# A change to a kernel

A Trainium2 kernel in raw Bass. Each change is traced through the code before it is run; then its result is given, and at the end why.

## The inputs

From the reference program:

~~~python
D_MODEL = 1024
BATCH = 1
SEQ = 512
DEPTH = 2
D_MIX = D_MODEL
HG_HEADS = 4
HG_DK = 128
HG_DV = 128
HG_W = HG_HEADS * HG_DV
HG_CHUNK = 64
NSA_HEADS = 8
NSA_KV_HEADS = 2
NSA_DH = 64
NSA_G = NSA_HEADS // NSA_KV_HEADS
NSA_W = NSA_HEADS * NSA_DH
KV_W = NSA_KV_HEADS * NSA_DH
CMP_BLOCK = 32
CMP_STRIDE = 16
CMP_HIDDEN = 128
SLC_BLOCK = 64
SLC_TOPK = 16
SLC_Q_BLOCK = 64
WINDOW = 512
Q_BLOCK = 128
FORCE_SCORE = 1e4
ROPE_THETA = 500000.0
ROPE_DIM = NSA_DH // 4
PLE_DIM = 256
RMS_EPS = 1e-6
IN_SPLITS = (HG_W,) * 5 + (NSA_W,) + (KV_W,) * 6 + (3 * NSA_HEADS, NSA_W)
IN_COLS = 5 * HG_W + NSA_W + 6 * KV_W + 3 * NSA_HEADS + NSA_W
MEM_LEN = 256
CONV_WIDTH = 256
CONV_K = 3
RET_HEADS = 4
RET_QK_DIM = 64
RET_V_DIM = 128
RET_CHUNK = 128
RET_QK = RET_HEADS * RET_QK_DIM
RET_V = RET_HEADS * RET_V_DIM
ROPE_BASE = 10000.0
SG_GROUPS = 4
SG_GROUP_DIM = 64
SG_WIDTH = SG_GROUPS * SG_GROUP_DIM
SG_CHUNK = 128
N_BRANCH = 3
XA_HEADS = 4
XA_HEAD_DIM = D_MODEL // XA_HEADS
def setup_inputs(seed=0):
    out = dict(first_inputs(seed))
    for name, value in second_inputs(seed + 1).items():
        if name != "x":
            out[name + "_2"] = value
    return out
def setup_inputs(seed=0):
    import zlib
    import numpy as np
    out = dict(_drawn_inputs(seed))
    spreads = {}
    factors = {'hgrn_onorm_g': 3.812,
     'nsa_qnorm_g': 8.0,
     'nsa_knorm_g': 8.0,
     'cmp_pe': 4.693,
     'ple_norm_g': 4.327,
     'ret_gn_2': 7.25,
     'sg_ln_2': 8.0,
     'norm_xa_2': 8.0,
     'norm_mem_2': 8.0,
     'norm_ffn_2': 2.951,
     'final_norm_2': 2.854}
    for name, (base, spread) in spreads.items():
        noise = np.random.default_rng([zlib.crc32(name.encode()), seed]).standard_normal(out[name].shape)
        drawn = base * np.exp(spread * noise) if base else spread * noise
        out[name] = __import__('jax').numpy.asarray(drawn.astype(out[name].dtype))
    for name, factor in factors.items():
        out[name] = (out[name] * factor).astype(out[name].dtype)
    return out
~~~

## The kernel

This version passes the check below. Parts that the changes do not touch are left out, as marked.

~~~python
from contextlib import ExitStack
import numpy as np
import concourse.bass as bass
from concourse import mybir
F32 = mybir.dt.float32
F32R = mybir.dt.float32r
BF16 = mybir.dt.bfloat16
U8 = mybir.dt.uint8
ALU = mybir.AluOpType
ACT = mybir.ActivationFunctionType
AX = mybir.AxisListType.X
P = 128
DEPTH = 2
D = 1024
T = 512
# ... lines 16 to 20 left out
HG = 4
LEVELS = 7
KV_LEVEL = LEVELS - 2
NH, NKV, DH = 8, 2, 64
NG = NH // NKV
NCMP = (T - 32) // 16 + 1
# ... lines 27 to 29 left out
MT = MEM // P
RH, RK, RV = 4, 64, 128
SGG = 4
XH, XD = 4, 256
# ... lines 34 to 75 left out
def tm_chunks(w, c0, cols, tiles=KD, step=2, k0=0):
# ... lines 77 to 79 left out
        self.sem, self.before, self.per = sem, before, per
        self.made = self.seen = 0
    def up(self):
        self.made += 1
        return self.sem, 1
# ... lines 85 to 91 left out
class Groups:
    def __init__(self, steps, groups_of, banks, filled, emptied):
        self.place, used, turn = {}, [0] * 8, {}
        for step in steps:
# ... lines 96 to 102 left out
    def ps(self, name):
        return self.banks[self.place[name][0]]
    def free(self, name, l):
        b, n = self.place[name]
        return self.e[b].at(l, n)
    def full(self, name):
        return self.f[self.place[name][0]].up()
    def filled(self, name, l):
        b, n = self.place[name]
        return self.f[b].at(l, n + 1)
    def empty(self, name):
        return self.e[self.place[name][0]].up()
    def evacuated(self, name, l):
        b, n = self.place[name]
        return self.e[b].at(l, n + 1)
# ... lines 118 to 121 left out
    for i, step in enumerate(main[first:]):
# ... lines 123 to 139 left out
def attention_steps():
# ... lines 141 to 144 left out
        after = [("c_val", qt, g), ("y_part", qt, g)] if br == 1 and kt == qt else []
# ... lines 146 to 149 left out
    while t < len(TURNS):
# ... lines 151 to 163 left out
        slot += [("recip", i) for i in weigh]
        for _ in range(2):
            if j < len(ROWS) and (j < P_ROWS or t > TURNS.index((ROWS[j - P_ROWS][0], UNITS[ROWS[j - P_ROWS][0]][0]))):
# ... lines 167 to 169 left out
                slot += [("score", j)]
# ... lines 171 to 180 left out
    assert j == len(ROWS)
    return out, [product(t) for t in range(len(TURNS) - TURN_LEAD, len(TURNS))]
FILL = [("w_out", 0, HG, 256 * c, 256) for c in range(2)]
def place(steps, at, more, ahead=False):
    i = steps.index(at) + (not ahead)
    steps[i:i] = more
def steps_one():
    main = (tm("v", "w_in", 1024, 512) + tm("go", "w_in", 1536, 512) + tm("z", "w_in", 2048, 512)
# ... lines 189 to 201 left out
    s = low[:2] + [("turn_high", "mix")] + low[2:] + hq[:3] + [("sums", "mix")] + hq[3:] + [("rows", "mix")]
    hf = fm("hf", "w_in", 512, HG)
    early, late = ([(f"forget_{x}", hh) for hh in range(HG)] for x in ("early", "late"))
    s += hf[:2] + early[:1] + hf[2:3] + early[1:2] + late[:1] + hf[3:] + early[2:3] + late[1:2]
    s += main[:1] + early[3:] + late[2:3] + main[1:2] + late[3:]
    s += merged_in(main[2:], side, 2)
    kc, nz = tm("kc", "w_in", 3072, 256, step=4), tm("nz", "w_in", 3864, 512)
# ... lines 209 to 223 stand in the diff
    place(main, ("value", 35), [("fill_add", 2)])
    place(main, ("value", 36), [("fill", 3, FILL[1])])
    place(main, ("value", 37), [("fill_add", 3)])
    pp = [tm(f"pp{n}", "w_pp", 512 * n, 512, tiles=2) for n in range(2)]
    s += main + [("p_turn",)] + out1[:1] + last[0] + last[1] + out1[1:2] + out0
# ... lines 229 to 233 left out
    for i, (step, after) in enumerate(zip(steps, steps[1:])):
# ... lines 235 to 237 left out
def sums_behind(steps):
# ... lines 239 to 241 left out
    out.insert(j, out.pop(i))
# ... lines 243 to 245 left out
def turn_groups(step, rows_bank):
    if step[0] == "rows":
        return [(("rows", step[1]), rows_bank)]
# ... lines 249 to 252 left out
def groups_one(step):
    kind = step[0]
    if kind in ("turn_low", "turn_high", "rows"):
# ... lines 256 to 275 left out
    if kind == "q_rope":
        return [(("qr", n), HIGH) for n in range(NG)]
    if kind == "k_turn":
        return [(("kT", g, br), HIGH) for g in range(NKV) for br in range(2)]
    if kind == "c_in":
# ... lines 281 to 286 stand in the diff
        return [(("ck",), HIGH)]
    if kind == "c_score":
        return [(("cs", step[1]), (7, 0, 1))]
    if kind == "c_turn":
        return [(("cp", step[1], g), (7, 0, 1)) for g in range(NKV)]
    if kind == "score":
# ... lines 293 to 295 left out
    if kind == "fill":
# ... lines 297 to 302 left out
def numbered(steps):
    chunks = [s for s in steps if s[0] in ("fm", "tm") or s[0] == "c_hid" or s[0] == "fill" and len(s) == 3]
    return {s: j for j, s in enumerate(chunks)}, [s[-1] for s in chunks]
HALVES = ((0, 12), (12, FT))
def steps_two():
# ... lines 308 to 312 left out
    s = low[:1] + [("turn_high", "mix")] + low[1:] + first + [("sums", "mix")] + g[:1] + [("rows", "mix")] + g[1:]
    s += tm("qk", "w_in_2", 768, 512) + tm("v", "w_in_2", 1280, 512)
    width = {"a": 2, "b": 4, "c": 2}
    def gate_of(b, n):
        return tm(f"g{b}{n}", "w_in_2", 2816 + D * "abc".index(b) + 512 * n, 512)
# ... lines 318 to 341 left out
    up = [x for f in range(FT) for x in (("fm", "u", f, ("w1_2", 0, KD, f * P, P)), ("fm", "w", f, ("w3_2", 0, KD, f * P, P)))]
# ... lines 343 to 355 left out
    kind = step[0]
    if kind in ("turn_low", "turn_high", "rows"):
# ... lines 358 to 391 left out
def build(nc, d, out, counts):
    made = []
    with ExitStack() as ctx:
# ... lines 395 to 404 left out
        ident = sb("ident", [P, P])
# ... lines 406 to 418 left out
        et = sb("et", [P, 2, T])
# ... lines 420 to 443 left out
        Ql = sb("Ql", [P, 2, T], where=one)
# ... lines 445 to 450 left out
        fa, fb, fc, ft = (tA[:, :], et[:, 0, :]), (tB[:, :], sq[:, 0, :]), (tC[:, :], sq[:, 1, :]), (Ql[:, 0, :], Ql[:, 1, :])
        chi1 = nc.alloc_sbuf_tensor_at("chi1", [P, 16, 2, NCMP], F32R, offset=decays_at)
        clo1 = nc.alloc_sbuf_tensor_at("clo1", [P, 16, 2, NCMP], F32R, offset=decays_at + 16 * 2 * NCMP * 4)
# ... lines 454 to 472 left out
        coef = sb("coef", [P, 8, NG], where=one)
        sumc = sb("sumc", [P, NH], where=one)
        qTn = qT
        cin = dE[:, :, :].rearrange("p a t -> p (a t)")[:, 0:16 * 2 * NCMP].rearrange("p (j g c) -> p j g c", j=16, g=2)
        cs = eB[:, 0:NH * NCMP].rearrange("p (h c) -> p h c", h=NH)
# ... lines 478 to 483 stand in the diff
        kvc = decays[:, :, :].rearrange("p i (w a d) -> p i w a d", a=2, d=DH)
        p_raw = kk[:, :, :, :].rearrange("p t b c -> p t (b c)")
        y = (qdec, kdec)
        with ExitStack() as early:
# ... lines 488 to 496 left out
        with ExitStack() as middle:
            chi0, clo0 = (sb(n, [P, 16, 2, NCMP], F32R, middle) for n in ("chi0", "clo0"))
# ... lines 499 to 502 left out
        def p_row(j):
# ... lines 504 to 506 left out
            t = (dE, Ql, Kl, At)[j // 2][:, j % 2]
# ... lines 508 to 617 left out
        dve_step, act_step = signal("dve_step"), signal("act_step")
# ... lines 619 to 648 left out
        def tensor_one(pe, l):
# ... lines 650 to 653 left out
            def turn(name, tiles, src, m=P):
                pe.wait_ge(*G.free(name, l))
                for i in range(tiles):
                    mm = pe.transpose(G.ps(name)[:, i * P:i * P + m], src(i), ident[0:m, 0:m])
                mm.then_inc(*G.full(name))
            def product(step, names, rows, k_of):
                _, kind, i, n, (_, k0, nk, _, cols) = step
                s = chunk(step)
                for tt in range(TT):
                    if i == 0:
                        pe.wait_ge(*G.free(names[tt], l))
                    for kk_ in range(nk):
                        a, b = rows[0][:, k_of(k0 + kk_), tt * P:(tt + 1) * P], rows[1][:, k_of(k0 + kk_), tt * P:(tt + 1) * P]
                        wh, wl = whi[:, s, kk_ * cols:(kk_ + 1) * cols], wlo[:, s, kk_ * cols:(kk_ + 1) * cols]
# ... lines 668 to 673 left out
                    if i == n - 1:
                        mm.then_inc(*G.full(names[tt]))
            def product_turned(step, names):
                _, kind, i, n, (_, k0, nk, _, cols) = step
                s = chunk(step)
                for m in range(NG):
                    if i == 0:
                        pe.wait_ge(*G.free(names[m], l))
                    for kk_ in range(nk):
                        a, b = xhi[:, k0 + kk_, :], xlo[:, k0 + kk_, :]
                        wh, wl = (w[:, s, kk_ * cols + m * P:kk_ * cols + (m + 1) * P] for w in (whi, wlo))
# ... lines 685 to 690 left out
                    if i == n - 1:
                        mm.then_inc(*G.full(names[m]))
# ... lines 693 to 709 left out
            def fm_part(name, s, ks):
                for k in ks:
                    wh, wl = whi[:, s, k * P:(k + 1) * P], wlo[:, s, k * P:(k + 1) * P]
# ... lines 713 to 718 left out
            def step_fm_low(step):
                name = step[2:4]
                s = chunk(step[1:])
                pe.wait_ge(*G.free(name, l))
# ... lines 723 to 726 left out
            def step_fm(step):
                name = step[1:3]
                s = chunk(step)
                if name in HALVED_ONE:
# ... lines 731 to 733 left out
                    fm_part(name, s, range(HALF, KD)).then_inc(*G.full(name))
                    return
                pe.wait_ge(*G.free(name, l))
                fm_part(name, s, range(KD)).then_inc(*G.full(name))
            def step_tm(step):
# ... lines 739 to 746 left out
                if kind[:2] == "pp":
                    pe.wait_ge(*G.evacuated(("pT", 1), l))
                    rows = (pT[:, 0], pT[:, 1])
                else:
                    rows = (xhi, xlo)
                product(step, [(kind, tt) for tt in range(TT)], rows, lambda k: k)
            def step_fill(step):
# ... lines 754 to 756 left out
                if tt == 0:
                    for c in range(2):
                        pe.wait_ge(*ring.split(l, number1[("fill", 3 * c, FILL[c])]))
                    pe.wait_ge(*G.evacuated(("yT", HG - 1), l))
                pe.wait_ge(*G.free(name, l))
                for c, s in enumerate(slots):
                    o = G.ps(name)[:, 256 * c:256 * (c + 1)]
                    for k in range(HG):
                        a, b = xhi[:, k, tt * P:(tt + 1) * P], xlo[:, k, tt * P:(tt + 1) * P]
                        wh, wl = whi[:, s, 256 * k:256 * (k + 1)], wlo[:, s, 256 * k:256 * (k + 1)]
# ... lines 767 to 771 left out
                mm.then_inc(*G.full(name))
# ... lines 773 to 788 left out
            def level_product(name, kl, ql):
                pe.wait_ge(*G.free(name, l))
# ... lines 791 to 793 left out
                mm.then_inc(*G.full(name))
            def kv_product(hh):
# ... lines 796 to 800 left out
                pe.wait_ge(*G.free(name, l))
# ... lines 802 to 804 left out
                mm.then_inc(*G.full(name))
            def step_hg_out(step):
# ... lines 807 to 811 left out
                pe.wait_ge(*G.free(name, l))
# ... lines 813 to 817 left out
                mm.then_inc(*G.full(name))
# ... lines 819 to 837 left out
            def step_c_in(step):
                w = step[1]
                if w == 0:
                    pe.wait_ge(params[0], l * PARAMS_ONE + PARAMS_ONE)
                    pe.wait_ge(*G.evacuated(("kc", TT - 1), l))
                    pe.wait_ge(*G.free(("pe",), l))
                    pe.transpose(G.ps(("pe",))[:, 0:P], pe_raw[:, :], ident[:, :]).then_inc(*G.full(("pe",)))
                for g in range(NKV):
                    turn(("ct", w, g), TT, lambda tt: kvc[:, tt, 2 * w + g].rearrange("p a d -> p (a d)"))
            def step_c_hid(step):
                w, i = step[1], step[2]
                name = ("ch", w)
                s = chunk(step)
# ... lines 851 to 870 stand in the diff
                        mm = pe.matmul(G.ps(("co",))[0:NCMP, (2 * w + g) * DH:(2 * w + g + 1) * DH],
                                       hid[:, w, g * NCMP:(g + 1) * NCMP], w2[:, w, :], start=True, stop=True)
                mm.then_inc(*G.full(("co",)))
            def step_c_key(step):
                pe.wait_ge(*kc_ready.next(l))
                pe.wait_ge(*G.free(("ck",), l))
                pe.transpose(G.ps(("ck",))[:, 0:P], kcn.rearrange("p g d -> p (g d)"), ident[:, :]).then_inc(*G.full(("ck",)))
            def step_c_score(step):
# ... lines 879 to 882 left out
                pe.wait_ge(*G.free(name, l))
                for m in range(NG):
                    mm = pe.matmul(G.ps(name)[:, m * P:(m + 1) * P], qTn[:, m, qt * P:(qt + 1) * P], kcT, start=True, stop=True)
                mm.then_inc(*G.full(name))
            def step_c_turn(step):
                qt = step[1]
                pe.wait_ge(*cp_ready.next(l))
                for g in range(NKV):
                    name = ("cp", qt, g)
                    pe.wait_ge(*G.free(name, l))
                    for m in range(NG):
                        mm = pe.transpose(G.ps(name)[0:NCMP, m * P:(m + 1) * P], ce[:, NG * g + m, :], ident[:, :])
                    mm.then_inc(*G.full(name))
            def step_c_val(step):
# ... lines 897 to 899 left out
                pe.matmul(G.ps(name)[:, :], vc[0:NCMP].rearrange("p g d -> p (g d)"), pcT[0:NCMP, g, :], start=False, stop=True)\
                    .then_inc(*G.full(name))
            def step_score(step):
# ... lines 903 to 908 left out
                pe.wait_ge(*G.free(name, l))
# ... lines 910 to 914 left out
                pe.matmul(diagonal, identb[:, :], causal[:, :].unsqueeze(1).to_broadcast([P, heads, P]), start=False, stop=True)\
                    .then_inc(*G.full(name))
            def step_turn(step):
# ... lines 918 to 922 left out
                pe.wait_ge(*G.free(name, l))
                for m in range(NG):
                    mm = pe.transpose(G.ps(name)[:, m * P:(m + 1) * P], p_share(u, m)[:, kt * P:(kt + 1) * P], ident[:, :])
                mm.then_inc(*G.full(name))
            def step_value(step):
# ... lines 928 to 933 left out
                if kt == 0 and br == 0:
                    pe.wait_ge(*G.free(name, l))
                pe.wait_ge(*G.evacuated(("t", t), l))
                pe.matmul(G.ps(name)[:, :], vhi[:, kt, br, :], Pt[:, slot, 0, :], start=(kt == 0 and br == 0), stop=False)
                pe.matmul(G.ps(name)[:, :], vlo[:, kt, br, :], Pt[:, slot, 0, :], start=False, stop=False)
                pe.matmul(G.ps(name)[:, :], vhi[:, kt, br, :], Pt[:, slot, 1, :], start=False, stop=False).then_inc(*v_done.up())
            table = {"fill": step_fill, "turn_low": step_turn_low, "turn_high": step_turn_high, "rows": step_rows, "fm_low": step_fm_low,
# ... lines 941 to 947 stand in the diff
                    table[step[0]](step)
        def scalar_one(act, l):
            G = G1
            eu = [None, None]
            n_read = [0]
            n_et = [0]
            n_sq = [0]
            sigs = dict(act_step=act_step[0], hi=hi_done[0], ex=exp_done[0], sq=sq_done[0], ss=ss_done[0], rs=rs_done[0])
            def link(ins):
                ins.then_inc(*sigs["act_step"].up())
                act.wait_ge(*sigs["act_step"].last(l))
            def one_over(x):
# ... lines 960 to 966 stand in the diff
                    act.wait_ge(*eu[i])
# ... lines 968 to 980 stand in the diff
                act.wait_ge(*(sigs["ss"].at(l, i - 1) if i >= 2 else fg_t.at(l, HG)))
                return sq[:, i % 2, :]
            def root(dst, src, count, cols, sums_made):
                if sums_made:
                    act.wait_ge(*sigs["ss"].at(l, sums_made))
                if sigs["rs"].made:
                    act.wait_ge(*sigs["rs"].last(l))
                rows = src.shape[0]
                link(nc.scalar.activation(lnv[0:rows, 0:cols], src, ACT.Ln, scale=1.0 / count, bias=eps[0:rows, :]))
                nc.scalar.activation(dst, lnv[0:rows, 0:cols], ACT.Exp, scale=-0.5).then_inc(*sigs["rs"].up())
            def scaled(dst, name, by):
                act.wait_ge(*G.filled(name, l))
                nc.scalar.activation(dst, G.ps(name)[:, :], ACT.Identity, scale=by).then_inc(*G.empty(name))
# ... lines 994 to 996 left out
            def hi(dst, name, src=None):
                act.wait_ge(*G.filled(name, l))
                nc.scalar.copy(dst, G.ps(name)[:, :] if src is None else src).then_inc(*sigs["hi"].up())
            sums_made = [0]
            def step_sums(step):
# ... lines 1002 to 1010 left out
                act.wait_ge(*sigs["rs"].last(l))
                link(nc.scalar.activation(minus[:, :], rstd[:, :], ACT.Identity, scale=-1.0))
            def turn_half(which, k0):
                gain = {"mix": gmix, "ple": gple}[which]
                for k in range(k0, k0 + HALF):
                    act.wait_ge(*G.filled((which, k), l))
                    nc.scalar.activation(xhi[:, k, :], G.ps((which, k))[:, :], ACT.Identity, scale=gain[:, k:k + 1])\
                      .then_inc(*sigs["hi"].up())
# ... lines 1019 to 1046 left out
            def step_tm(step):
# ... lines 1048 to 1050 left out
                for tt in range(TT):
# ... lines 1052 to 1055 left out
                    elif kind == "go":
                        act.wait_ge(*G.filled(name, l))
                        nc.scalar.activation(ghg[:, tt, :], G.ps(name)[:, :], ACT.Exp, scale=minus_r).then_inc(*G.empty(name))
                        act.wait_ge(*G.evacuated(name, l))
                        link(nc.scalar.activation(ghg[:, tt, :], ghg[:, tt, :], ACT.Ln, bias=1.0))
                        nc.scalar.activation(ghg[:, tt, :], ghg[:, tt, :], ACT.Exp, scale=-1.0).then_inc(*go_ready.up())
# ... lines 1062 to 1067 left out
                    elif kind == "nq":
# ... lines 1069 to 1073 left out
                        nc.scalar.activation(place, G.ps(name)[:, :], ACT.Square, scale=r).then_inc(*G.empty(name))
                        sums_made[0] += 1
                    elif kind == "kc":
# ... lines 1077 to 1079 left out
                        nc.scalar.activation(kvc[:, tt, :, 1, :], src, ACT.Identity, scale=r).then_inc(*G.empty(name))
# ... lines 1081 to 1091 left out
            def level_decay(hh, lv):
                act.wait_ge(*d_ready.next(l))
                nc.scalar.activation(dE[:, lv % 2, :], dE[:, lv % 2, :], ACT.Exp).then_inc(*e_ready.up())
# ... lines 1095 to 1100 left out
            def chunk_decays(hh):
# ... lines 1102 to 1108 left out
                nc.scalar.activation(ebl[:, hh % 2, :], bT[:, hh, P - 1::P], ACT.Exp).then_inc(*prep_exp.up())
# ... lines 1110 to 1115 left out
            def step_hg_out(step):
# ... lines 1117 to 1119 left out
                nc.scalar.activation(place, G.ps(name)[:, :], ACT.Square).then_inc(*sigs["sq"].up())
# ... lines 1121 to 1132 left out
            def step_q_rope(step):
                for n in range(NG):
                    act.wait_ge(*G.filled(("qr", n), l))
                    for g, part in enumerate(GROUP):
                        nc.scalar.copy(qhl[part, g * NG + n, :], G.ps(("qr", n))[part, :]).then_inc(*sigs["hi"].up())
# ... lines 1138 to 1152 left out
            def step_c_in(step):
                w = step[1]
                if w == 0:
                    copy_group(peT[:, :, :].rearrange("p w j -> p (w j)"), ("pe",), G.ps(("pe",))[:, 0:32])
                act.wait_ge(*G.evacuated(("ct", w, 1), l))
# ... lines 1158 to 1164 stand in the diff
                ps = G.ps(("co",))
                link(nc.scalar.activation(kcT, ident[:, :], ACT.Identity, scale=0.0))
                nc.scalar.copy(vc[0:NCMP].rearrange("p g d -> p (g d)"), ps[0:NCMP, P:2 * P])
                nc.scalar.activation(place[0:NCMP, 0:P], ps[0:NCMP, 0:P], ACT.Square).then_inc(*sigs["sq"].up())
                sums_made[0] += 1
                root(rsc[0:NCMP, :], ssc[0:NCMP, :], DH, 2, sums_made[0])
            def step_c_key(step):
                act.wait_ge(*G.filled(("ck",), l))
                nc.scalar.copy(kcT[0:DH, 0:NCMP], G.ps(("ck",))[0:DH, 0:NCMP])
                nc.scalar.copy(kcT[DH:P, DH:DH + NCMP], G.ps(("ck",))[DH:P, 0:NCMP]).then_inc(*G.empty(("ck",)))
            def step_c_exp(step):
                act.wait_ge(*cs_ready.next(l))
                nc.scalar.activation(ce, cs, ACT.Exp).then_inc(*ce_done.up())
            def step_c_turn(step):
# ... lines 1179 to 1181 left out
                for g in range(NKV):
                    copy_group(pcT[0:NCMP, g, :], ("cp", qt, g), G.ps(("cp", qt, g))[0:NCMP, :])
            def step_exp(step):
# ... lines 1185 to 1190 left out
                if j >= P_ROWS:
                    before = ROWS[j - P_ROWS][0]
                    act.wait_ge(*G.filled(("t", TURNS.index((before, UNITS[before][0]))), l))
                act.wait_ge(*nm_ready[0].next(l))
                for w in range(heads):
                    at = slice(w * n, (w + 1) * n)
                    ins = nc.scalar.activation(p_row(j)[:, at], G.ps(name)[:, at], ACT.Exp, bias=nm[:, j % 4, w:w + 1],
# ... lines 1198 to 1204 left out
            def step_y_part(step):
                qt, g = step[1:]
                if g == NKV - 1:
                    act.wait_ge(*G.evacuated(("o_a", qt, g), l))
                    nc.scalar.copy(xhi[:, HG:KD, qt * P:(qt + 1) * P], y[qt % 2].rearrange("p (n q) -> p n q", n=NG)).then_inc(*sigs["hi"].up())
            table = {"sums": step_sums, "z_exp": step_gate, "nz_exp": step_gate,
# ... lines 1211 to 1221 left out
        def vector_one(dve, l):
            G = G1
            tt_, ts, stt = nc.vector.tensor_tensor, nc.vector.tensor_scalar, nc.vector.scalar_tensor_tensor
            step_sig, hi_s, ex, sq_s, ss_s, rs = dve_step[0], hi_done[0], exp_done[0], sq_done[0], ss_done[0], rs_done[0]
# ... lines 1226 to 1229 left out
            def et_place():
                i = n_et[0] % 2
                n_et[0] += 1
                dve.wait_ge(*ex.next(l))
                return et[:, i, :]
# ... lines 1235 to 1459 left out
            def step_c_in(step):
# ... lines 1461 to 1464 left out
                for g in range(NKV):
                    name = ("ct", w, g)
                    dve.wait_ge(*G.filled(name, l))
                    for a in range(2):
                        rows = slice(a * DH, (a + 1) * DH)
                        tok = G.ps(name)[rows, :].rearrange("p (c j a) -> p a j c", j=8, a=2)[:, a]
                        for b in range(2):
                            pe8 = peT[rows, w, 8 * b:8 * b + 8].unsqueeze(2).to_broadcast([DH, 8, NCMP])
                            ins = tt_(cin[rows, 8 * b:8 * b + 8, g, :], tok[:, :, b:b + NCMP], pe8, ALU.add)
                    ins.then_inc(*G.empty(name))
                dve.wait_ge(*hi_s.next(l))
                tt_((clo0, clo1)[w][:, :, :, :].rearrange("p j g c -> p (j g c)"), cin.rearrange("p j g c -> p (j g c)"),
                    (chi0, chi1)[w][:, :, :, :].rearrange("p j g c -> p (j g c)").bitcast(F32), ALU.subtract).then_inc(*clo_ready.up())
# ... lines 1478 to 1485 stand in the diff
                dve.wait_ge(*sq_s.next(l))
                nc.vector.tensor_reduce(ssc[0:NCMP, :], place.rearrange("p (g d) -> p g d", g=NKV), AX, ALU.add).then_inc(*ss_s.up())
                dve.wait_ge(*rs.next(l))
                tt_(kcn[0:NCMP], G.ps(("co",))[0:NCMP, 0:P].rearrange("p (g d) -> p g d", g=NKV),
                    rsc[0:NCMP, :].unsqueeze(2).to_broadcast([NCMP, NKV, DH]), ALU.mult).then_inc(*G.empty(("co",)))
                dve.wait_ge(*G.evacuated(("co",), l))
                tt_(kcn[0:NCMP], kcn[0:NCMP], kg[0:NCMP, 0, :].unsqueeze(1).to_broadcast([NCMP, NKV, DH]), ALU.mult).then_inc(*kc_ready.up())
            def step_c_score(step):
                qt = step[1]
                bias = k1["cbias"][:, qt * NCMP:(qt + 1) * NCMP].unsqueeze(1)
# ... lines 1496 to 1498 left out
                for g in range(NKV):
                    ins = tt_(cs[:, g * NG:(g + 1) * NG, :], ps[:, g, :, 0:NCMP], bias.to_broadcast([P, NG, NCMP]), ALU.add)
# ... lines 1501 to 1503 left out
                tt_(cs, cs, mx[:, :].unsqueeze(2).to_broadcast([P, NH, NCMP]), ALU.subtract).then_inc(*cs_ready.up())
            def step_c_weigh(step):
                qt = step[1]
                bias = k1["cbias"][:, qt * NCMP:(qt + 1) * NCMP].unsqueeze(1)
                dve.wait_ge(*ce_done.next(l))
                link(stt(ce, bias.to_broadcast([P, NH, NCMP]), 0.0, ce, ALU.is_ge, ALU.mult))
# ... lines 1510 to 1513 left out
                tt_(ce, ce, sumc[:, :].unsqueeze(2).to_broadcast([P, NH, NCMP]), ALU.mult).then_inc(*cp_ready.up())
# ... lines 1515 to 1528 left out
            def step_weigh(step):
# ... lines 1530 to 1532 left out
                m = slice(i * HEADS[qt], (i + 1) * HEADS[qt])
# ... lines 1534 to 1538 left out
            def step_y_part(step):
                qt, g = step[1:]
                name, part = ("o_a", qt, g), slice(g * DH, (g + 1) * DH)
                at = slice(qt * P, (qt + 1) * P)
# ... lines 1543 to 1552 left out
                at = h[:, step[1], 0:T]
                dve.wait_ge(*G.filled(name, l))
                tt_(at, at, G.ps(name)[:, :], ALU.add).then_inc(*G.empty(name))
            table = {"fill_add": step_fill_add, "sums": step_sums, "z_gate": step_z_gate, "nz_gate": step_nz_gate,
                     "turn_low": step_turn_low, "turn_high": step_turn_high, "rows": step_rows, "fm": step_fm,
# ... lines 1558 to 1564 stand in the diff
                    table[step[0]](step)
        def tensor_two(pe, l):
            G, ring = G2, ring2
            def chunk(step):
                pe.wait_ge(*ring.split(l, number2[step]))
                return number2[step] % SLOTS
            def turn(name, tiles, src):
                pe.wait_ge(*G.free(name, l))
                for i in range(tiles):
                    mm = pe.transpose(G.ps(name)[:, i * P:(i + 1) * P], src(i), ident[:, :])
                mm.then_inc(*G.full(name))
            def normed(name, tiles, src, dg):
                pe.wait_ge(*G.free(name, l))
                for tt in range(tiles):
                    mm = pe.matmul(G.ps(name)[:, tt * P:(tt + 1) * P], src(tt), dg[:, tt, :], start=True, stop=True)
                mm.then_inc(*G.full(name))
# ... lines 1581 to 1594 left out
            def step_rows(step):
                pe.wait_ge(*rep_ready[1].next(l))
                turn(("rows", step[1]), TT, lambda tt: diag[:, tt, :])
# ... lines 1598 to 1601 left out
            def fm_part(name, s, ks):
                rhs = (mmT[:, 0], mmT[:, 1]) if name[0] == "xk" else (xhi, xlo)
                o = G.ps(name)[:, 0:rhs[0].shape[2]]
                for k in ks:
# ... lines 1606 to 1609 left out
                    wh, wl = whi[:, s, k * P:(k + 1) * P], wlo[:, s, k * P:(k + 1) * P]
# ... lines 1611 to 1616 left out
            def step_fm_low(step):
                name = step[2:4]
                s = chunk(step[1:])
                pe.wait_ge(*G.free(name, l))
# ... lines 1621 to 1626 left out
            def step_fm(step):
                name = step[1:3]
                s = chunk(step)
                if name not in HALVED_TWO:
                    pe.wait_ge(*G.free(name, l))
                    fm_part(name, s, range(KD)).then_inc(*G.full(name))
# ... lines 1633 to 1636 left out
                fm_part(name, s, range(HALF, KD)).then_inc(*G.full(name))
            def step_tm(step):
                _, kind, i, n, (_, k0, nk, _, cols) = step
                rows, base, tiles = (xhi, xlo), 0, TT
                if kind[0] == "y":
                    rows = {"a": yaT, "b": ybT, "c": ycT}[kind[1]]
# ... lines 1643 to 1650 left out
                    rows = (rows[:, 0], rows[:, 1])
                elif kind[:2] == "xv":
                    rows, tiles = (mmT[:, 0], mmT[:, 1]), MT
                elif kind[0] == "d":
                    rows, base = (gT[:, 0], gT[:, 1]), HALVES[int(kind[1])][0]
# ... lines 1656 to 1663 left out
                for tt in range(tiles):
                    if kind[:2] == "xw" and k0 < 4:
                        rows = (xoT[:, 0], xoT[:, 1])
                    name = (kind, tt)
                    if i == 0:
                        pe.wait_ge(*G.free(name, l))
                    at = slice(tt * P, (tt + 1) * P)
                    for kk_ in range(nk):
                        a, b = rows[0][:, k0 + kk_ - base, at], rows[1][:, k0 + kk_ - base, at]
                        wh, wl = whi[:, s, kk_ * cols:(kk_ + 1) * cols], wlo[:, s, kk_ * cols:(kk_ + 1) * cols]
# ... lines 1674 to 1678 left out
                    if i == n - 1:
                        mm.then_inc(*G.full(name))
# ... lines 1681 to 1686 left out
            def step_ret_in(step):
# ... lines 1688 to 1693 left out
                pe.wait_ge(*G.free(name, l))
# ... lines 1695 to 1697 left out
                mm.then_inc(*G.full(name))
# ... lines 1699 to 1702 left out
                pe.wait_ge(*G.free(name, l))
# ... lines 1704 to 1706 left out
                mm.then_inc(*G.full(name))
            def step_ret_out(step):
# ... lines 1709 to 1713 left out
                pe.wait_ge(*G.free(name, l))
# ... lines 1715 to 1719 left out
                mm.then_inc(*G.full(name))
# ... lines 1721 to 1727 left out
            def step_sg_mix(step):
                pe.wait_ge(*sg_ready.next(l))
                pe.wait_ge(*G.evacuated(("ws",), l))
                for tt in range(TT):
                    name = ("vm", tt)
                    pe.wait_ge(*G.free(name, l))
# ... lines 1734 to 1736 left out
                    mm.then_inc(*G.full(name))
# ... lines 1738 to 1747 left out
            def scores(u):
                hh, qt = divmod(u, TT)
                name = ("xs", hh, qt)
                pe.wait_ge(*G.free(name, l))
# ... lines 1752 to 1757 left out
                mm.then_inc(*G.full(name))
# ... lines 1759 to 1775 left out
            def step_xout(step):
# ... lines 1777 to 1780 left out
                for i in range(2):
                    name, cols = ("xo", hh, i), slice(hh * XD + i * P, hh * XD + (i + 1) * P)
                    pe.wait_ge(*G.free(name, l))
# ... lines 1784 to 1787 left out
                    mm.then_inc(*G.full(name))
# ... lines 1789 to 1799 left out
        def high_part(act, l, chunks, ring, j):
            _, _, nk, _, cols = chunks[j % len(chunks)]
            act.wait_ge(*ring.loaded(l, j))
            act.wait_ge(*ring.parts_free(l, j))
            nc.scalar.copy(whi[:, j % SLOTS, 0:nk * cols], raw[:, j % SLOTS, 0:nk * cols]).then_inc(hi_split, 1)
        def scalar_two(act, l):
            G = G2
            eu, n_et, n_sq, n_read, sums_made = [None, None], [0], [0], [0], [0]
            step_sig, hi_s, ex, sq_s, ss_s, rs = act_step[1], hi_done[1], exp_done[1], sq_done[1], ss_done[1], rs_done[1]
# ... lines 1809 to 1822 left out
            def one_over(x):
                link(nc.scalar.activation(x, x, ACT.Ln, bias=1.0))
                nc.scalar.activation(x, x, ACT.Exp, scale=-1.0).then_inc(*ex.up())
            def gate(name, src):
                place = exp_place(name)
                act.wait_ge(*G.evacuated(name, l))
                link(nc.scalar.activation(place, src, ACT.Exp, scale=-1.0))
                one_over(place)
# ... lines 1831 to 1836 left out
            def root(dst, src, count, cols, need):
# ... lines 1838 to 1842 left out
                nc.scalar.activation(dst, lnv[:, 0:cols], ACT.Exp, scale=-0.5).then_inc(*rs.up())
# ... lines 1844 to 1846 left out
            def scaled(dst, name, by):
                act.wait_ge(*G.filled(name, l))
                nc.scalar.activation(dst, G.ps(name)[:, :], ACT.Identity, scale=by).then_inc(*G.empty(name))
# ... lines 1850 to 1865 left out
            def turn_half(which, k0):
                gain = {"mix": gmix, "xa": gxa, "ffn": gffn}[which]
                for k in range(k0, k0 + HALF):
                    act.wait_ge(*G.filled((which, k), l))
                    nc.scalar.activation(xhi[:, k, :], G.ps((which, k))[:, :], ACT.Identity, scale=gain[:, k:k + 1]).then_inc(*hi_s.up())
# ... lines 1871 to 1876 left out
            def step_mem(step):
# ... lines 1878 to 1881 left out
                for k in range(KD):
                    act.wait_ge(*G.filled(("mm", k), l))
                    nc.scalar.activation(mmT[:, 0, k, :], G.ps(("mm", k))[:, 0:MEM], ACT.Identity, scale=gmem[:, k:k + 1]).then_inc(*hi_s.up())
# ... lines 1885 to 1899 left out
            def gated(i):
                act.wait_ge(*G.evacuated(("w", i), l))
                nc.scalar.copy(gT[:, 0, i % HALVES[0][1], :], et[:, (n_et[0] - 1) % 2, :]).then_inc(*hi_s.up())
# ... lines 1903 to 1917 left out
            def branch_exps(kind):
                for tt in range(TT):
# ... lines 1920 to 1924 left out
                    nc.scalar.activation(branch_at(kind, tt), G.ps((kind, tt))[:, :], ACT.Exp, scale=minus[:, tt:tt + 1]).then_inc(*G.empty((kind, tt)))
            def step_gate_rest(step):
                kind = step[1]
                for tt in range(TT):
# ... lines 1929 to 1931 left out
                    nc.scalar.activation(x, x, ACT.Exp, scale=-1.0).then_inc(*gate_ready.up())
            def step_tm(step):
# ... lines 1934 to 1941 left out
                for tt in range(MT if kind[:2] == "xv" else TT):
# ... lines 1943 to 1951 left out
                    elif kind == "g":
# ... lines 1953 to 1955 left out
                        nc.scalar.activation(e, G.ps(name)[:, :], ACT.Exp, scale=minus_r).then_inc(*G.empty(name))
# ... lines 1957 to 2020 left out
        def vector_two(dve, l):
            G = G2
            tt_, ts, stt = nc.vector.tensor_tensor, nc.vector.tensor_scalar, nc.vector.scalar_tensor_tensor
            step_sig, hi_s, ex, sq_s, ss_s, rs = dve_step[1], hi_done[1], exp_done[1], sq_done[1], ss_done[1], rs_done[1]
# ... lines 2025 to 2028 left out
            def et_place():
                i = n_et[0] % 2
                n_et[0] += 1
                dve.wait_ge(*ex.next(l))
                return et[:, i, :]
# ... lines 2034 to 2089 left out
                    lo(mmT[:, 1, k, :], ("mm", k), mmT[:, 0, k, :], src=G.ps(("mm", k))[:, 0:MEM], gain=gmem[:, k:k + 1])
# ... lines 2091 to 2306 left out
        def weights(spec, l, g=None):
            key, k0, nk, c0, cols = spec
            if g is not None and key == "w_in":
                c0, cols = c0 + g * NG * DH, NG * DH
# ... lines 2311 to 2320 left out
        def _(sp):
# ... lines 2322 to 2340 left out
            def stage(l, chunks, ring, emptied, load_params):
                for j, spec in enumerate(chunks):
# ... lines 2343 to 2346 left out
                    _, _, nk, _, cols = spec
                    sp.wait_ge(*ring.raw_free(l, j))
                    for g in pieces(spec):
                        rows = slice(g * DH, (g + 1) * DH) if g is not None and spec[0] == "w_out" else slice(0, P)
# ... lines 2351 to 2468 left out
        def _(act):
# ... lines 2470 to 2473 left out
            nc.scalar.activation(e2, e2, ACT.Exp).then_inc(act_setup, 1)
# ... lines 2475 to 2482 left out
            for k in range(HALF):
# ... lines 2484 to 2486 left out
                nc.scalar.activation(xhi[:, k, :], banks[HIGH[k]][:, :], ACT.Identity, scale=mix_gains[:, 0, k:k + 1]).then_inc(first_hi, 1)
# ... lines 2488 to 2493 left out
            for tt in range(TT):
# ... lines 2495 to 2497 left out
                nc.scalar.activation(lnv[:, tt:tt + 1], ss[:, tt:tt + 1], ACT.Ln, scale=1.0 / D, bias=eps[:, :]).then_inc(fin_step, 1)
                act.wait_ge(fin_step, 2 * tt + 2)
                nc.scalar.activation(rstd[:, tt:tt + 1], lnv[:, tt:tt + 1], ACT.Exp, scale=-0.5).then_inc(fin_root, 1)
# ... lines 2501 to 2546 left out
~~~

## The check

Each version is built for the chip and then run in the instruction-level simulator with its race detector on. The run must end, and the outputs must be finite and agree with the reference within bounds. A version can fail by a data race, a semaphore race, a deadlock, NaN or inf, wrong values, a read of memory that it has not written, or a refusal by the build. The simulator fills memory that was never written with NaN and refuses most reads of bytes that still belong to an earlier tile.

## Change 1, to the kernel above

~~~diff
--- before.py
+++ after.py
@@ -209,15 +209,18 @@
     hid = [[("c_hid", w, i, (f"cmp_w1_{w}", 8 * i, 8, 0, P)) for i in range(2)] for w in range(2)]
     s += kc[:1] + [("q_root",)] + kc[1:] + nz[:1] + [("q_norm",), ("k_norm",), ("z_gate", 3)] + nz[1:2]
     s += [("c_in", 0), ("k_pair",), ("c_in", 1)] + nz[2:] + [("hg_turn", h) for h in range(HG)] + [("nz_exp", 0)]
-    s += hid[0][:1] + [("nz_gate", 0), ("q_rot",)] + hid[0][1:] + [("k_turn",)] + hid[1][:1] + [("q_rope",)] + hid[1][1:]
-    s += [("nz_exp", 1), ("c_out",), ("nz_gate", 1)]
+    s += hid[0][:1] + [("nz_gate", 0), ("q_rot",)] + hid[0][1:] + [("k_turn",)] + hid[1][:1] + [("c_flip", 0), ("q_rope",)] + hid[1][1:]
+    s += [("nz_exp", 1), ("nz_gate", 1)]
     main, last = attention_steps()
-    main.insert(1, ("c_key",))
+    i = main.index(("score", 2))
+    assert main[:i] == [("score", 0), ("c_score", 0), ("exp", 0), ("score", 1), ("c_exp", 0), ("exp", 1), ("recip", 0)]
+    main[:i] = [("c_flip", 1), ("score", 0), ("exp", 0), ("c_out",), ("score", 1), ("c_key",), ("exp", 1), ("recip", 0), ("c_score", 0)]
+    main.insert(main.index(("score", 2)) + 1, ("c_exp", 0))
     for gate, before in ((("nz_exp", 2), ("exp", 1)), (("nz_exp", 3), ("exp", 2)), (("nz_gate", 2), ("weigh", 1)), (("nz_gate", 3), ("weigh", 2))):
         main.insert(main.index(before), gate)
     out0 = tm("out0", "w_out", 0, 512, tiles=HG, k0=HG)
     out1, pg1 = tm("out1", "w_out", 512, 512), tm("pg1", "w_pg", 512, 512)
-    place(main, ("score", 0), [("fill", 0, FILL[0])], ahead=True)
+    place(main, ("c_flip", 1), [("fill", 0, FILL[0])], ahead=True)
     place(main, ("score", 2), [("fill", 1)])
     place(main, ("turn", 2), [("fill_add", 0), ("fill_add", 1)], ahead=True)
     place(main, ("value", 33), [("fill", 2)])
@@ -281,6 +284,8 @@
         return ([(("pe",), HIGH)] if step[1] == 0 else []) + [(("ct", step[1], g), HIGH) for g in range(NKV)]
     if kind == "c_hid":
         return [(("ch", step[1]), (0,))] if step[2] == 0 else []
+    if kind == "c_flip":
+        return [(("cf", step[1]), (0,))]
     if kind == "c_out":
         return [(("co",), HIGH)]
     if kind == "c_key":
@@ -478,6 +483,7 @@
         ce = kdx[:, 0:NH * NCMP].rearrange("p (h c) -> p h c", h=NH)
         pcT = et[0:32, :, :]
         hid = Ql[:, 0, 0:4 * NCMP].rearrange("p (w c) -> p w c", w=2)
+        hidr = Ql[:, 0, P:3 * P].rearrange("p (w n) -> p w n", w=2)
         kcn = Ql[:, 1, 0:P].rearrange("p (g d) -> p g d", g=NKV)
         vc = eB[0:32, 256:256 + P].rearrange("p (g d) -> p g d", g=NKV)
         kcT = eB[:, 384:512]
@@ -851,20 +857,26 @@
                 if i == 0:
                     pe.wait_ge(*clo_ready.next(l))
                     pe.wait_ge(*G.free(name, l))
-                o = G.ps(name)[:, 0:2 * NCMP]
+                o = G.ps(name)[0:2 * NCMP, 0:P]
                 for j in range(8):
                     a, b = (x[:, 8 * i + j].rearrange("p g c -> p (g c)") for x in ((chi0, clo0), (chi1, clo1))[w])
                     wh, wl = whi[:, s, j * P:(j + 1) * P], wlo[:, s, j * P:(j + 1) * P]
-                    mm = pe.matmul(o, wh, a, start=(i == 0 and j == 0), stop=False)
+                    mm = pe.matmul(o, a, wh, start=(i == 0 and j == 0), stop=False)
                     if j == 0:
                         mm.then_inc(chunk_begun, 1)
-                    pe.matmul(o, wh, b, start=False, stop=False)
-                    mm = pe.matmul(o, wl, a, start=False, stop=(i == 1 and j == 7))
+                    pe.matmul(o, a, wl, start=False, stop=False)
+                    mm = pe.matmul(o, b, wh, start=False, stop=(i == 1 and j == 7))
                 if i == 1:
                     mm.then_inc(*G.full(name))
+            def step_c_flip(step):
+                w = step[1]
+                name = ("cf", w)
+                pe.wait_ge(*G.evacuated(("ch", w), l))
+                pe.wait_ge(*G.free(name, l))
+                pe.transpose(G.ps(name)[:, 0:2 * NCMP], hidr[0:2 * NCMP, w, :], ident[0:2 * NCMP, 0:2 * NCMP]).then_inc(*G.full(name))
             def step_c_out(step):
                 for w in range(2):
-                    pe.wait_ge(*G.evacuated(("ch", w), l))
+                    pe.wait_ge(*G.evacuated(("cf", w), l))
                 pe.wait_ge(*G.free(("co",), l))
                 for w in range(2):
                     for g in range(NKV):
@@ -941,7 +953,7 @@
                      "fm": step_fm, "tm": step_tm, "p_turn": step_p_turn, "hg_prep": step_hg_prep,
                      "hg_level": step_hg_level, "hg_same": step_hg_same, "hg_out": step_hg_out, "hg_turn": step_hg_turn,
                      "q_norm": step_q_norm, "q_rope": step_q_rope, "k_turn": step_k_turn, "c_in": step_c_in,
-                     "c_hid": step_c_hid, "c_out": step_c_out, "c_key": step_c_key, "c_score": step_c_score, "c_turn": step_c_turn, "c_val": step_c_val,
+                     "c_hid": step_c_hid, "c_flip": step_c_flip, "c_out": step_c_out, "c_key": step_c_key, "c_score": step_c_score, "c_turn": step_c_turn, "c_val": step_c_val,
                      "score": step_score, "turn": step_turn, "value": step_value}
             for step in steps1:
                 if step[0] in table:
@@ -960,7 +972,7 @@
                 act.wait_ge(*sigs["act_step"].last(l))
                 link(nc.scalar.activation(x, x, ACT.Ln, bias=1.0))
                 return nc.scalar.activation(x, x, ACT.Exp, scale=-1.0)
-            def gate(name, cols=T, src=None, scale=-1.0):
+            def gate(name, cols=T, src=None, scale=-1.0, rows=P):
                 i = n_et[0] % 2
                 n_et[0] += 1
                 if eu[i]:
@@ -968,13 +980,13 @@
                 if src is None:
                     eu[i] = G.evacuated(name, l)
                     act.wait_ge(*G.filled(name, l))
-                    src = G.ps(name)[:, 0:cols]
+                    src = G.ps(name)[0:rows, 0:cols]
                 else:
                     n_read[0] += 1
                     eu[i] = et_read[0].at(l, n_read[0])
                     act.wait_ge(*G.evacuated(name, l))
-                nc.scalar.activation(et[:, i, 0:cols], src, ACT.Exp, scale=scale).then_inc(*sigs["act_step"].up())
-                one_over(et[:, i, 0:cols]).then_inc(*sigs["ex"].up())
+                nc.scalar.activation(et[0:rows, i, 0:cols], src, ACT.Exp, scale=scale).then_inc(*sigs["act_step"].up())
+                one_over(et[0:rows, i, 0:cols]).then_inc(*sigs["ex"].up())
             def square_place():
                 i = n_sq[0]
                 n_sq[0] += 1
@@ -1158,7 +1170,7 @@
                 nc.scalar.copy((chi0, chi1)[w][:, :, :, :], cin).then_inc(*sigs["hi"].up())
             def step_c_hid(step):
                 if step[2] == 1:
-                    gate(("ch", step[1]), 2 * NCMP)
+                    gate(("ch", step[1]), P, rows=2 * NCMP)
             def step_c_out(step):
                 place = square_place()
                 act.wait_ge(*G.filled(("co",), l))
@@ -1478,8 +1490,13 @@
             def step_c_hid(step):
                 if step[2] == 1:
                     name = ("ch", step[1])
-                    e = et_place()[:, 0:2 * NCMP]
-                    tt_(hid[:, step[1], :], e, G.ps(name)[:, 0:2 * NCMP], ALU.mult).then_inc(*G.empty(name))
+                    rows = slice(0, 2 * NCMP)
+                    e = et_place()[rows, 0:P]
+                    tt_(hidr[rows, step[1], :], e, G.ps(name)[rows, 0:P], ALU.mult).then_inc(*G.empty(name))
+            def step_c_flip(step):
+                name = ("cf", step[1])
+                dve.wait_ge(*G.filled(name, l))
+                nc.vector.tensor_copy(hid[:, step[1], :], G.ps(name)[:, 0:2 * NCMP]).then_inc(*G.empty(name))
             def step_c_out(step):
                 place = sq[0:NCMP, n_sq[0] % 2, 0:P]
                 n_sq[0] += 1
@@ -1558,7 +1575,7 @@
                      "forget_early": step_forget_early, "forget_late": step_forget_late, "tm": step_tm, "p_turn": step_p_turn, "hg_prep": step_hg_prep,
                      "hg_level": step_hg_level, "hg_kv": step_hg_kv, "hg_out": step_hg_out, "hg_turn": step_hg_turn,
                      "q_root": step_q_norm, "q_rot": step_q_rot, "q_rope": step_q_rope, "k_norm": step_k_norm, "k_turn": step_k_turn, "c_in": step_c_in,
-                     "c_hid": step_c_hid, "c_out": step_c_out, "c_score": step_c_score, "c_weigh": step_c_weigh,
+                     "c_hid": step_c_hid, "c_flip": step_c_flip, "c_out": step_c_out, "c_score": step_c_score, "c_weigh": step_c_weigh,
                      "score": step_score, "recip": step_recip, "weigh": step_weigh, "turn": step_turn, "y_part": step_y_part}
             for step in sums_behind(followed(steps1)):
                 if step[0] in table:
~~~

### Trace

1. Hunks in order.
   - steps_one: `("c_flip", 0)` goes between `hid[1][:1]` and `hid[1][1:]`. `("c_out",)` moves into `main`, whose head becomes c_flip 1, score 0, exp 0, c_out, score 1, c_key, exp 1, recip 0, c_score 0. `("c_exp", 0)` goes after score 2, and fill 0 is placed before c_flip 1.
   - groups_one: new PSUM group `("cf", w)`, bank list `(0,)`.
   - build: new view `hidr = Ql[:, 0, P:3 * P]`, 2 x 128 columns.
   - tensor_one: c_hid swaps operands, output [62, 128]. New step_c_flip. c_out waits on cf instead of ch. Table entry added.
   - scalar_one: `gate` takes `rows`; c_hid calls it with 128 columns and 62 rows.
   - vector_one: c_hid writes hidr. New step_c_flip copies PSUM into hid. Table entry added.

2. Shapes first. NCMP = (512 - 32)//16 + 1 = 31, so 2*NCMP = 62 and 4*NCMP = 124. `pe.matmul(o, a, wh, ...)` has a stationary operand of [128, 62] and a moving operand of [128, 128], giving [62, 128]. The output of 128 fp32 is 512 bytes, inside one 2 KiB bank. The three products are a·wh, a·wl and b·wh, the same terms as before, transposed. Start falls on i=0, j=0; stop falls on i=1, j=7. The arithmetic holds.

3. Do hidr and hid share bytes? hid is `Ql[:, 0, 0:124]`, hidr is columns 128 to 383, and kcn is in `Ql[:, 1, 0:128]`. They are disjoint. hidr rows 0 to 61 are written by the VectorE c_hid multiply, and the transpose reads `hidr[0:62, w, :]` with a 62 x 62 identity, giving [128, 62]. That matches the copy into `hid[:, w, :]`, which is 62 wide. No unwritten byte is read here.

4. The activation side: `et[0:rows, i, 0:cols]` is written for 62 rows and 128 columns, and VectorE reads `et_place()[rows, 0:P]` with the same rows. In `gate`, `eu[i] = G.evacuated(name, l)` still names the ch group, whose emptying increment is on the multiply that reads et. That guard is intact.

5. Now the PE order around the first flip, from the new line `hid[1][:1] + [("c_flip", 0), ("q_rope",)] + hid[1][1:]`. `hid[1]` is `[c_hid 1 part 0, c_hid 1 part 1]`. The full sequence is c_hid (0,0), nz_gate 0, q_rot, c_hid (0,1), k_turn, c_hid (1,0), c_flip 0, q_rope, c_hid (1,1). PE walks `for step in steps1`, so c_flip 0 is traced between the two halves of the ch1 accumulation group.

6. Which banks? `return [(("ch", step[1]), (0,))] if step[2] == 0 else []` opens ch in bank 0 at part 0, and `return [(("cf", step[1]), (0,))]` gives cf only bank 0 as well. Let k be the number of bank 0 groups before ch0. Groups are placed in step order, so ch0 has n = k, ch1 has n = k+1 and cf0 has n = k+2. No group with another bank choice between them (k_turn uses HIGH, and its place is elsewhere) is needed for the argument; any extra one only raises the indices. The allocation lines inside `Groups.__init__` are left out, but `free` is `self.e[b].at(l, n)` and `evacuated` is `self.e[b].at(l, n + 1)`, which fix n as the count of earlier groups in the bank.

7. Suspicion: can cf0 be granted its bank while ch1 is still open? step_c_flip 0 waits `G.evacuated(("ch", 0), l)`, emptied count k+1, which the VectorE multiply of w=0 supplies. It then waits `G.free(("cf", 0), l)`, emptied count k+2 in the layer's numbering. The (k+2)th increment must come from emptying ch1.

8. Who empties ch1? Only the VectorE c_hid step: `if step[2] == 1:` followed by the multiply with `.then_inc(*G.empty(name))`. That multiply first needs `dve.wait_ge(*ex.next(l))`, fed by the ScalarE `gate`, which does `act.wait_ge(*G.filled(name, l))`. ch1 is filled by `if i == 1: mm.then_inc(*G.full(name))`, inside PE c_hid (1,1).

9. c_hid (1,1) is after c_flip 0 in the same PE instruction stream, and PE is stopped at its wait. So PE waits for e[0] at k+2; e[0] at k+2 waits for VectorE; VectorE waits for ScalarE; ScalarE waits for f[0] at ch1; f[0] at ch1 waits for PE. The cycle has no exit. Could another group's emptying raise e[0] instead? Bank 0 groups are serial, and no later bank 0 group can be filled with PE stopped.

10. Does VectorE's order open a way out? Its table also has c_flip, which waits `G.filled(("cf", 0), l)`. The reordering in `followed` has left-out lines, but no VectorE order can produce ch1 contents that PE has not filled. If the placement were instead to number cf0 ahead of ch1, c_hid (1,0) at `pe.wait_ge(*G.free(name, l))` would wait for cf0, which comes later on PE: also a cycle.

11. Does the attention half add anything earlier? c_flip 1 stands after c_hid (1,1), with fill 0 before it; it is beyond the stall. c_out now precedes score 1, and exp rows 2 and 3, if p_row indexes Ql there, wait for scores issued after c_out and c_key. By the page on PSUM, MATMULs start and complete in program order, so those reads precede the overwrite. The new `assert main[:i] == ...` depends on attention_steps, partly left out; no printed line contradicts it.

12. Operand legality: VectorE `tensor_copy` from PSUM to SBUF takes one PSUM tensor input, and the transpose writes PSUM from PE. Both are allowed, so no refusal is visible.

13. Weighing: the cycle at c_flip 0 is independent of timing and is met on the first pass, before the attention steps. Every other place closes or lies behind it. The forecast is that PE will stop at the bank 0 wait of c_flip 0 and the run will end in a deadlock.

Verdict before the run: it deadlocks (chance of passing: 3 in 100).

### Result

The version deadlocked.

~~~text
DeadlockException: Deadlock detected!
simulate(): machine quiescent with 14 timeline(s) still parked — deadlock:
  Core 0: ACT waits for PE, PE waits for ACT.
  The program has branches, so an instruction said to be still to come may never run.
  Core 0: ACT is stuck at I-8438 (TensorCopy, kernel.py:1149): filled5 (Sem105) is 17 and must be >= 18. PE I-11954 (Matmult, kernel.py:723) adds 1 on each pass of its loop, and PE is stuck in that loop at I-13722; 78 more instructions would add to i
~~~

## Trying a fix

Steps 6 to 9 found the cycle: PE at c_flip 0 waits for ch1 in bank 0. ACT stands one step earlier than step 8 says, at the q_rope copy of line 1149: filled5 is 17, the needed 18 is a qr group behind the flip on PE. The message is cut.

~~~diff
--- before.py
+++ after.py
@@ -210,5 +210,5 @@
     s += kc[:1] + [("q_root",)] + kc[1:] + nz[:1] + [("q_norm",), ("k_norm",), ("z_gate", 3)] + nz[1:2]
     s += [("c_in", 0), ("k_pair",), ("c_in", 1)] + nz[2:] + [("hg_turn", h) for h in range(HG)] + [("nz_exp", 0)]
-    s += hid[0][:1] + [("nz_gate", 0), ("q_rot",)] + hid[0][1:] + [("k_turn",)] + hid[1][:1] + [("c_flip", 0), ("q_rope",)] + hid[1][1:]
+    s += hid[0][:1] + [("nz_gate", 0), ("q_rot",)] + hid[0][1:] + [("k_turn",), ("c_flip", 0)] + hid[1][:1] + [("q_rope",)] + hid[1][1:]
     s += [("nz_exp", 1), ("nz_gate", 1)]
     main, last = attention_steps()
~~~

Bank 0 now runs ch0, cf0, ch1, cf1. The flip waits only for ch0, and ch1 waits for the VectorE copy of cf0, which stands before it in every stream. HIGH keeps its order and the chunks keep their numbers. The risk is a left-out weight split that holds VectorE before the copy, or a fault behind the stall: the bank of fill 0, the bank of ck against score 1, or a reader of Ql where hidr now lies. Chance of passing: 66 in 100.

The patched version passed the check.

The run confirms that moving `("c_flip", 0)` ahead of `hid[1][:1]` cures the deadlock (the patched version was not run on a chip). It gives up an overlap: ch1's first half already had to wait for the VectorE multiply that empties ch0, and it now waits for w=0's flip and VectorE copy as well. That VectorE meets the copy before c_hid (1,0) rested on the left-out body of `followed`; the pass agrees. No other printed line needs mending.

## Why change 1 failed

A group's free-wait needs every earlier group of its bank emptied: `self.e[b].at(l, n)`, with n fixed by step order. So no later group's free-wait may be made in a bank whose open group is filled by a later instruction of the waiting engine. Before the change, `c_out` followed both halves of `hid[1]` and no new group opened in bank 0 between them.

The code settles the chip: PE executes its own stream, and no other instruction supplies the increment, so a chip would hang too (not run).

The trace in hindsight. The forecast was right. Steps 6 to 9 decided it.

Step 9 is false in "ScalarE waits for f[0] at ch1": ScalarE is stopped earlier, in `q_rope`. PE's block at the flip holds up both, so the finding stands. Its "VectorE waits for ScalarE" skips a wait too: unless the left-out lines of `followed` reorder the steps, VectorE meets its own c_flip 0 before the multiply of ch1, and there it waits for PE to fill cf0. The printed part of the message does not name the semaphore at which PE stands; that it is bank 0's emptied count is read from the code, and the patch, which moves only the flip, bears it out.

Step 6 rested partly on the left-out body of `Groups.__init__`; the results agree with its reading. The failing run stopped before the attention steps. The patched version ran through them and passed, so the doubt about `Ql` in the try did not come true in the check.

To carry over. When a new PSUM group is added between the parts of an accumulation still open, check that its bank list does not force it into that group's bank: its free-wait then needs an emptying that later instructions on the same engine must enable.
